# A change to a kernel

A Trainium2 kernel in Tile. Each change is traced through the code before it is run; then its result is given, and at the end why.

## The inputs

From the reference program:

~~~python
D_MODEL = 1024
BATCH = 1
SEQ = 512
DEPTH = 1
D_RNN = D_MODEL // 2
N_RNN_BLOCKS = 8
RNN_BLOCK = D_RNN // N_RNN_BLOCKS
CONV_WIDTH = 4
CONV_LEFT = 2
LRU_C = 8.0
N_ATTN_HEADS = 8
HEAD_DIM = 64
D_ATTN = N_ATTN_HEADS * HEAD_DIM
DILATED_PATTERNS = ((128, 1), (512, 4), (2048, 16))
Q_BLOCK = 128
N_BUCKETS = 32
MAX_DISTANCE = 1024
D_MIX = D_RNN + D_ATTN
D_IN = 2 * D_RNN + 3 * D_ATTN
D_FF = 4 * D_MODEL
EPS = 1e-6
NEG_INF = -1e30
kernel_name = "hybrid_rglru_dilated_attn_block"
_drawn_inputs = setup_inputs
def setup_inputs(seed: int = 0) -> dict:
    key = jax.random.key(seed)
    ks = jax.random.split(key, 24)
    f32 = jnp.float32
    def nrm(k, shape, s):
        return jax.random.normal(k, shape, f32) * s
    def gain(k, shape):
        return 1.0 + 0.02 * jax.random.normal(k, shape, f32)
    def lam(k):
        u = jax.random.uniform(k, (DEPTH, D_RNN), f32, minval=0.9, maxval=0.999)
        s = u ** (1.0 / LRU_C)
        return jnp.log(s) - jnp.log1p(-s)
    return {
        "x": jax.random.normal(ks[0], (BATCH, SEQ, D_MODEL), f32),
        "attn_norm_g": gain(ks[1], (DEPTH, D_MODEL)),
        "w_in": nrm(ks[2], (DEPTH, D_MODEL, D_IN), D_MODEL ** -0.5),
        "conv_w": nrm(ks[3], (DEPTH, CONV_WIDTH, D_RNN), CONV_WIDTH ** -0.5),
        "conv_b": nrm(ks[4], (DEPTH, D_RNN), 0.01),
        "lru_wa_fwd": nrm(ks[5], (DEPTH, N_RNN_BLOCKS, RNN_BLOCK, RNN_BLOCK), RNN_BLOCK ** -0.5),
        "lru_ba_fwd": nrm(ks[6], (DEPTH, D_RNN), 0.01),
        "lru_wx_fwd": nrm(ks[7], (DEPTH, N_RNN_BLOCKS, RNN_BLOCK, RNN_BLOCK), RNN_BLOCK ** -0.5),
        "lru_bx_fwd": nrm(ks[8], (DEPTH, D_RNN), 0.01),
        "lru_lam_fwd": lam(ks[9]),
        "lru_wa_bwd": nrm(ks[10], (DEPTH, N_RNN_BLOCKS, RNN_BLOCK, RNN_BLOCK), RNN_BLOCK ** -0.5),
        "lru_ba_bwd": nrm(ks[11], (DEPTH, D_RNN), 0.01),
        "lru_wx_bwd": nrm(ks[12], (DEPTH, N_RNN_BLOCKS, RNN_BLOCK, RNN_BLOCK), RNN_BLOCK ** -0.5),
        "lru_bx_bwd": nrm(ks[13], (DEPTH, D_RNN), 0.01),
        "lru_lam_bwd": lam(ks[14]),
        "rel_bias": nrm(ks[15], (N_BUCKETS, N_ATTN_HEADS), 0.5),
        "norm_rnn_g": gain(ks[16], (DEPTH, D_RNN)),
        "norm_attn_g": gain(ks[17], (DEPTH, D_ATTN)),
        "w_out": nrm(ks[18], (DEPTH, D_MIX, D_MODEL), D_MIX ** -0.5),
        "mlp_norm_g": gain(ks[19], (DEPTH, D_MODEL)),
        "w_up": nrm(ks[20], (DEPTH, D_MODEL, D_FF), D_MODEL ** -0.5),
        "w_down": nrm(ks[21], (DEPTH, D_FF, D_MODEL), D_FF ** -0.5),
        "final_norm_g": gain(ks[22], (D_MODEL,)),
    }
def setup_inputs(seed=0):
    import zlib
    import numpy as np
    out = dict(_drawn_inputs(seed))
    spreads = {}
    factors = {'lru_ba_fwd': 41.056,
     'lru_bx_fwd': 31.713,
     'lru_ba_bwd': 41.651,
     'lru_bx_bwd': 30.773,
     'norm_rnn_g': 74.933,
     'norm_attn_g': 79.315,
     'mlp_norm_g': 14.172,
     'final_norm_g': 22.615}
    for name, (base, spread) in spreads.items():
        noise = np.random.default_rng([zlib.crc32(name.encode()), seed]).standard_normal(out[name].shape)
        drawn = base * np.exp(spread * noise) if base else spread * noise
        out[name] = __import__('jax').numpy.asarray(drawn.astype(out[name].dtype))
    for name, factor in factors.items():
        out[name] = (out[name] * factor).astype(out[name].dtype)
    return out
~~~

## The kernel

This version passes the check below. Parts that the changes do not touch are left out, as marked.

~~~python
import math
from collections import deque
from contextlib import ExitStack
import numpy as np
import concourse.bass as bass
import concourse.tile as tile
from concourse import mybir
from concourse._compat import with_exitstack
from concourse.masks import make_identity
FT = mybir.dt.float32
FR = mybir.dt.float32r
AF = mybir.ActivationFunctionType
OP = mybir.AluOpType
P = 128
S = 512
D = 1024
KD = D // P
NH = 8
DH = 64
# ... lines 20 to 31 left out
TH = S // 2
NL = 3
WN = 160
NBC = NH * 2 * S // P
NK = TH + WN
# ... lines 37 to 39 left out
for _n, _w in (("w0", 4), ("w1", 4), ("w2", 4), ("w3", 4), ("cb", 4),
# ... lines 41 to 48 left out
QUADS = ((4, 8, 12), (0, 8, 12, 4))
ON_ACT = {(h, f, k) for h in range(2) for f in QUADS[h] if (h, f) != (0, 4) for k in ("21", "22", "t3", "t4")}
OSEQ = ("11", "s2", "s3", "s4", "21", "s1", "22")
# ... lines 52 to 78 left out
def hybrid_kernel(ctx: ExitStack, tc, xw0, xw, xn, w_in, w_v, w_out, w_up, w_dn, gates, vecs, bias, fg, out):
    nc = tc.nc
    consts = ctx.enter_context(tc.tile_pool(name="consts", bufs=1))
    big = ctx.enter_context(tc.tile_pool(name="big", bufs=1))
    stream = ctx.enter_context(tc.tile_pool(name="stream", bufs=3))
    work = ctx.enter_context(tc.tile_pool(name="work", bufs=1))
    dram = ctx.enter_context(tc.tile_pool(name="dram", bufs=1, space=bass.MemoryType.DRAM))
    psum = ctx.enter_context(tc.tile_pool(name="psum", bufs=1, space=bass.MemoryType.PSUM))
# ... lines 87 to 95 stand in the diff
        return psum.tile([P, S], FT, name=name, tag=tag, bufs={"pj": 4, "gs": 2, "et": 2}[tag])
    def f(t):
        return t.bitcast(FT)
    vt = consts.tile([P, NVEC], FT, name="vt")
    def vec(n, i):
        return vt[:, VEC[n] + i:VEC[n] + i + 1]
    epsb = consts.tile([P, 1], FT, name="epsb")
    nc.vector.memset(epsb, EPS)
    ident = consts.tile([P, P], FT, name="ident")
    make_identity(nc, ident)
    mhalf = consts.tile([P, 4], FT, name="mhalf")
    nc.gpsimd.memset(mhalf, -0.5)
    warm = consts.tile([P, 1], FT, name="warm")
    act(warm, epsb, AF.Exp)
    pwarm = ps_("pwarm", "et")
    one = nc.const_aps.tensor(1.0, [P, P], FT)
    for _ in range(8):
        nc.tensor.matmul(pwarm[:, :P], lhsT=one, rhs=one, start=True, stop=True)
    def softplus_consts():
        ts, tt = nc.gpsimd.tensor_scalar, nc.gpsimd.tensor_tensor
        lam = vt[:, VEC["lam"]:VEC["lam"] + 8]
        e8, sp, z, z2, pl = [small(n, 8) for n in ("e8", "sp8", "z8", "z28", "pl8")]
        cneg = consts.tile([P, 8], FT, name="cneg")
        chalf = consts.tile([P, 8], FT, name="chalf")
        stt(e8, lam, -1.0, lam, op0=OP.mult, op1=OP.max)
        nc.vector.tensor_scalar(sp, lam, -1.0, 0.0, op0=OP.mult, op1=OP.max)
        yield
        act(e8, e8, AF.Exp, scale=-1.0)
        yield
        nc.vector.tensor_scalar(z, e8, 2.0, None, op0=OP.add)
        nc.vector.reciprocal(z, z)
        tt(z, z, e8, op=OP.mult)
        tt(z2, z, z, op=OP.mult)
        ts(pl, z2, 1.0 / 19, 1.0 / 17, op0=OP.mult, op1=OP.add)
        for c in (15, 13, 11, 9, 7, 5, 3, 1):
            if c == 7:
                yield
            tt(pl, pl, z2, op=OP.mult)
            ts(pl, pl, 1.0 / c, None, op0=OP.add)
        tt(pl, pl, z, op=OP.mult)
        ts(pl, pl, 2.0, None, op0=OP.mult)
        tt(sp, pl, sp, op=OP.add)
        ts(cneg, sp, -LRU_C, None, op0=OP.mult)
        ts(chalf, sp, 0.5 * LRU_C, None, op0=OP.mult)
        yield cneg, chalf
    spc = softplus_consts()
    chunks = []
    chunks.extend([None] * 3)
    chunks.append(w_in[3])
    for ct in range(4, 8):
        chunks.append(w_in[ct])
    for kp in range(4):
        chunks.append(w_v[kp])
    for p in range(4):
        chunks.append(w_in[8 + p])
        chunks.append(w_in[12 + p])
    for n in range(2):
        for q in range(2):
            chunks.append(w_out[0, n, q])
    for n in OSEQ:
        chunks.append(("o", n))
    cu, cq, cd_ = {}, {}, []
    for h in range(2):
        for kind, f0 in up_steps(h):
            if kind == "n":
                cu[h, f0] = len(chunks)
                chunks.append(w_up[h * HF + f0])
            else:
                cq[h, f0, kind] = len(chunks)
                chunks.append((h, kind, f0, "u"))
# ... lines 166 to 170 left out
    C_G, C_V, C_QK, C_WO, C_WA, C_UP = 4, 8, 12, 20, 24, 31
    raws, splits = {}, {}
    st = {"rc": 0}
# ... lines 174 to 189 left out
            r = stream.tile([P, 1024], FT, name="wraw", tag="wraw", bufs=3)
            nc.sync.dma_start(r, source(chunks[i]))
            raws[i] = r
    held, swap = {}, {}
# ... lines 194 to 197 left out
    def conv_hi(i):
        if i < len(chunks):
            i = swap.get(i, i)
            hi = stream.tile([P, 1024], FR, name="whi", tag="whi", bufs=4)
            if i in ON_DVE:
                nc.vector.tensor_copy(hi, raws[i])
            else:
                act(hi, raws[i], AF.Copy)
            splits[i] = (hi,)
    remade = {}
    def remake(i):
        remade[i] = [g_("wlo", FR) for _ in range(2)]
        for n, t in enumerate(remade[i]):
            act(t, raws[i][:, n * S:(n + 1) * S], AF.Copy, scale=-1.0)
        for n, t in enumerate(remade[i]):
            nc.gpsimd.dma_start(f(t), raws[i][:, n * S:(n + 1) * S], accum_op=OP.add)
    def conv_lo(i):
        if i < len(chunks):
            i = swap.get(i, i)
            r = raws.pop(i)
            if i in remade:
                splits[i] += (remade.pop(i),)
                return
            lo = stream.tile([P, 1024], FR, name="wlo", tag="wlo", bufs=4)
            nc.vector.tensor_tensor(lo, r, f(splits[i][0]), op=OP.subtract)
            splits[i] += (lo,)
            c = chunks[i]
            if isinstance(c, tuple) and c[0] == "o":
                return
            if isinstance(c, tuple) and len(c) == 4:
# ... lines 228 to 234 left out
                elif kind in ("t2", "21"):
                    held[kind] = r
                    if len(held) == 2:
                        t = held.pop("t2")
                        nc.vector.tensor_tensor(t, t, held.pop("21"), op=OP.add)
# ... lines 240 to 243 left out
            elif isinstance(c, tuple) and c[1][0] == "s":
                nxt = {"s1": ("s2", "22"), "s2": ("s4", "21")}.get(c[1])
                if nxt:
                    nc.gpsimd.dma_start(r, wblock(c[0], nxt[1], c[2]), accum_op=OP.add)
                    raws[cd_[c[0]] + {"s2": 2 * NQ + 2 * c[2], "s4": 6 * NQ + c[2]}[nxt[0]]] = r
# ... lines 249 to 260 left out
    def mm3(o, a, b, first, last, on=False):
        nc.tensor.matmul(o, lhsT=a[0], rhs=b[0], start=bool(first), stop=False, skip_group_check=on)
        nc.tensor.matmul(o, lhsT=a[0], rhs=b[1], start=False, stop=False, skip_group_check=on)
        nc.tensor.matmul(o, lhsT=a[1], rhs=b[0], start=False, stop=bool(last), skip_group_check=on)
    gwr = {}
    def gate_load(t):
        gwr[t] = g_("gwr", shape=(P, 4 * DH))
        nc.sync.dma_start(gwr[t], gates[t])
    h_hi = big.tile([P, KD, S], FR, name="h_hi", tag="bigA")
# ... lines 270 to 276 stand in the diff
        else:
            xwt.append(work.tile([P, 1024], FT, name="tw", tag="tw", bufs=4)[:, :XW if k else XG + 3 * P])
        if k == 0:
            nc.sync.dma_start(xwt[0][:, :XG], xw0[:, :XG])
            nc.sync.dma_start(xwt[0][:, XG:], xw0[:, XG:])
            nc.gpsimd.tensor_copy(ag, xwt[0][:, S:XG])
            w03 = g_("w03")[:, :P]
            nc.sync.dma_start(w03, w_in[3][:, :P])
        else:
            nc.sync.dma_start(xwt[k], xw[k - 1])
        if k == 6:
            nc.sync.dma_start(vt, vecs)
    sqx = {}
# ... lines 290 to 296 stand in the diff
            nc.vector.tensor_scalar(h_hi[:, k, c:], x[:, c:], g, None, op0=OP.mult)
            if k == 0:
                nc.vector.tensor_copy(hi[:, :2 * P], w[:, :2 * P])
                act(hi[:, 2 * P:3 * P], w[:, 2 * P:], AF.Copy)
            else:
                nc.vector.tensor_copy(hi[:, :3 * P], w)
        else:
            act(h_hi[:, k, :], x, AF.Copy, scale=g)
            act(hi[:, :3 * P], w, AF.Copy)
        stt(h_lo[:, k, :], x, g, f(h_hi)[:, k, :], op0=OP.mult, op1=OP.subtract)
        nc.vector.tensor_tensor(lo[:, :3 * P], w, f(hi)[:, :3 * P], op=OP.subtract)
        if k == 0:
            act(hi[:, 3 * P:], w03, AF.Copy)
            nc.vector.tensor_tensor(lo[:, 3 * P:], w03, f(hi)[:, 3 * P:], op=OP.subtract)
        w3.append((hi, lo))
    def sq(k):
        sqx[k] = g_("sqx")
        act(sqx[k], xwt[k][:, :S], AF.Square)
    def addsq(k):
        nc.vector.tensor_tensor(sqx[0], sqx[0], sqx.pop(k), op=OP.add)
# ... lines 317 to 333 left out
    def wk(c, k):
        if c < 3 or (c, k) == (3, 0):
            return tuple(t[:, c * P:(c + 1) * P] for t in w3[k])
        hi, lo = splits[c]
        return (hi[:, k * P:(k + 1) * P], lo[:, k * P:(k + 1) * P])
    def fan(t, c, n, w):
        base = t[:, c:c + 1]
        return bass.AP(tensor=base.tensor, offset=base.offset, ap=[base.ap[0]] + ([[1, n]] if n > 1 else []) + [[0, w]])
    def rows_of(cols, tag):
        pr = ps_("prow", tag)
        for tt in range(4):
            nc.tensor.transpose(pr[:, tt * P:(tt + 1) * P], cols(tt), ident)
        return pr
    def rstd_cols(ssc, n):
        v = small("rv", 4)
        nc.vector.tensor_scalar(v, ssc, 1.0 / n, EPS, op0=OP.mult, op1=OP.add)
        r = consts.tile([P, 4], FT, name="rcol_%d" % st["rc"])
        st["rc"] += 1
# ... lines 352 to 358 left out
    def turned(ss, tag):
        pc = ps_("pcs", tag)
        for tt in range(4):
# ... lines 362 to 376 left out
    pxr = {t: ps_("pxr", "pj") for t in range(4)}
    for k in range(KD):
        if k < 2:
            for i, (a, b) in enumerate(((0, 0), (0, 1), (1, 0))):
# ... lines 381 to 385 left out
        for t in range(3):
            mm3(pxr[t], wk(t, k), hk(k), False, k == KD - 1)
            if k == KD - 1 and t == 0:
                sqt = turned(sqx[0], "et")
    bt = consts.tile([P, 2 * NBC], FT, name="bt")
    nbd = dram.tile([NH, 2 * S], FT, name="nbd")
    def bias_prep():
        stt(bt[:, :NBC], bt[:, :NBC], -1.0, bt[:, NBC:], op0=OP.mult, op1=OP.subtract)
        nc.gpsimd.dma_start(bass.AP(tensor=nbd.tensor, offset=nbd.offset, ap=[[NBC, P], [1, NBC]]), bt[:, :NBC])
    tws = {}
    def load_tw(h, v):
        t = work.tile([P, 1024], FT, name="tw", tag="tw", bufs=4)[:, :2 * WN + TH + P]
        b = nbd.offset + h * 2 * S
        nc.sync.dma_start(t[:, WN:WN + TH + P], bass.AP(tensor=nbd.tensor, offset=b, ap=[[1, P], [1, TH + P]]))
        k = TH - WN - v
        nc.sync.dma_start(bass.AP(tensor=t.tensor, offset=t.offset, ap=[t.ap[0], [WN + TH + P, 2], [1, WN]]),
                          bass.AP(tensor=nbd.tensor, offset=b + S + k, ap=[[1, P], [P - 1 + v - k, 2], [1, WN]]))
        tws[h, v] = t
    def by_parity(t):
        return t.rearrange("p (s n) -> p s n", s=2)
    def in_turn(t):
        return t.rearrange("p (n s) -> p s n", s=2)
    halves = (slice(0, 64), slice(64, 128))
    xc, gt, gact = {}, {}, {}
    xrt = {}
# ... lines 411 to 417 stand in the diff
        xr, c = xrt.pop(t), xc[t]
# ... lines 419 to 428 stand in the diff
    PG = ("gs", "et", "gs", "et", "pj", "pj", "pj", "gs", "et", "gs", "et", "pj", "pj", "pj", "pj", "gs")
    def lru_gates():
        tags = iter(PG)
        for t in range(4):
            for j in range(2):
                pg = [ps_("pg", next(tags)) for _ in range(2)]
                for d in range(2):
                    for b in range(2):
                        c = slice((2 * d + j) * DH, (2 * d + j + 1) * DH)
                        nc.tensor.matmul(pg[d][halves[b ^ d]], lhsT=gwr[t][halves[b], c], rhs=xc[t][halves[b]], start=True, stop=True)
                for d in range(2):
                    m = 2 * d + j
                    gact[t, m] = g_("ga")
                    act(gact[t, m], pg[d], AF.Sigmoid, bias=vec(("ba0", "bx0", "ba1", "bx1")[m], t))
    def lru_x(t):
        for m, x in ((1, xc[t]), (3, xcs.pop(t))):
# ... lines 445 to 455 stand in the diff
    def lru_sqrt(t):
        for d in range(2):
            act(gact[t, 2 * d], gact[t, 2 * d], AF.Sqrt)
    def lru_gelu(t):
        act(gt[t], gt[t], AF.Gelu_apprx_tanh)
    def scan_ops(t):
        hs = []
        def one(d):
            def pre():
                r, ix, a = gact[t, 2 * d], gact.pop((t, 2 * d + 1)), lru_a[t, d]
                stt(r, a, 1.0, r, op0=OP.add, op1=OP.mult)
                nc.vector.tensor_tensor(ix, ix, r, op=OP.mult)
                hs.append(ix)
            def run():
                r, ix, a = gact.pop((t, 2 * d)), hs.pop(), lru_a.pop((t, d))
# ... lines 471 to 474 left out
                hs.append(r)
            return [pre, run]
        ops = one(0)
        p1, r1 = one(1)
        def pre1():
            keep = hs.pop()
            p1()
            hs.append(keep)
# ... lines 483 to 497 stand in the diff
    ssy = {}
    pend = {}
    def y_sq(y, half):
        t = g_("ysq")
        act(t, y, AF.Square)
        pend.setdefault(half, deque()).append(t)
    def y_add(half):
        q = pend[half].popleft()
# ... lines 506 to 509 left out
    def y_hi(k, y):
        ycat[k] = (g_("yh", FR), g_("yl", FR))
        act(ycat[k][0], y, AF.Copy, scale=vec("yg", k))
    def y_lo(k, y):
        hi, lo = ycat[k]
        stt(lo, y, vec("yg", k), f(hi), op0=OP.mult, op1=OP.subtract)
# ... lines 516 to 520 left out
    def proj_thunks(c, tag, done, fed):
        o = {}
        def mk(k):
            def run():
                if k == 0:
                    o["p"] = ps_("pp", tag)
# ... lines 527 to 537 left out
    def weave(main, sub, first, step):
        for n, th in enumerate(main):
# ... lines 540 to 553 left out
    rstd = row_tile(rcol, "et")
# ... lines 555 to 607 left out
    gsteps = [th for t in range(4) for th in proj_thunks(C_G + t, "et" if t == 1 else "pj", gate_done(t), t > 1)]
    for n, th in enumerate(gsteps):
# ... lines 610 to 612 left out
    vtag = {0: "et", 2: "gs", 3: "gs", 1: "et"}
    vs = big.tile([P, 4, S], FT, name="vs", tag="bigC")
    steps = [(k, tt) for k in range(KD) for tt in (0, 2, 3, 1)]
    for n, (k, tt) in enumerate(steps):
        c = C_V + k // 2
        if k == 0:
            pv[tt] = ps_("pv", vtag[tt])
        hi, lo = splits[c]
        sl = slice((k % 2) * S, (k % 2 + 1) * S)
        tsl = slice(tt * P, (tt + 1) * P)
        mm3(pv[tt], (h_hi[:, k, tsl], h_lo[:, k, tsl]), (hi[:, sl], lo[:, sl]), k == 0, k == KD - 1)
        feed(c, n % 8)
        step(32 + n)
        if k == KD - 1:
            act(vs[:, tt, :], pv[tt], AF.Copy, scale=rcol[:, tt:tt + 1])
    raw, qs_ = {}, {}
    def q_evac(p, pp):
        t = raw[p, 0] = g_("qraw")
        stt(t[:, ::-1], pp, -(DH ** -0.5), rstd, op0=OP.mult, op1=OP.mult)
# ... lines 632 to 635 left out
    def s_hi(p, is_k):
        if is_k:
            pool, tag = (work, "kk") if p % 2 else (big, "bigD")
            kks[p] = pool.tile([P, 2, S + TH], FR, name="kk", tag=tag, bufs=1)
            t = kks[p][:, 0, :S]
        else:
            t = qs_[p, 0] = g_("qh", FR)
        act(t, raw[p, is_k], AF.Copy)
    def s_lo(p, is_k):
        x = raw.pop((p, is_k))
# ... lines 646 to 649 left out
        else:
            t = qs_[p, 1] = g_("ql", FR)
            nc.vector.tensor_tensor(t, x, f(qs_[p, 0]), op=OP.subtract)
    et, en, zs = {}, {}, {}
    psq = {}
    QT = ((1, 0), (1, 1), (0, 0), (0, 1))
    QSEQ = (0, 3, 1, 2)
    def att_s(p, us):
        for u in us:
            psq[p, u] = [ps_("ps", "pj" if u % 2 else "gs") for _ in range(2)]
        for i, (a, b) in enumerate(((0, 0), (0, 1), (1, 0))):
            for u in us:
                qt = QSEQ[u]
                w = {(0, 0): TH + TH - WN, (0, 1): 0, (1, 0): TH - WN, (1, 1): TH}[QT[qt]]
                for e, r in enumerate(halves):
                    nc.tensor.matmul(psq[p, u][e][:, :NK], lhsT=qs_[p, a][r, P * qt:P * qt + P], rhs=kks[p][r, b, w:w + NK], start=i == 0, stop=i == 2)
    def att_e(p, u):
        qt = QSEQ[u]
        par, far = QT[qt]
        v = int(par != far)
        if u == 0:
            en[2 * p], en[2 * p + 1] = {}, {}
            zs[p] = small("zz", 8)
        pss = psq.pop((p, u))
# ... lines 674 to 680 stand in the diff
            act(x, x, AF.Exp, scale=-1.0, bias=mn, accum_out=zs[p][:, 4 * e + qt:4 * e + qt + 1])
            en[h][qt] = t
            if u in (1, 3):
# ... lines 684 to 689 stand in the diff
        oth = [(2 * par + a, (TH + P * hj if a else P * hj)) for a in range(2)]
        return (own + oth, slice(0, NK)) if hj else (oth + own, slice(S - NK, S))
    def att_t(h, jt):
        pt = ps_("pt", "et")
        bs = list(enumerate(blocks(jt)[0]))
# ... lines 695 to 701 stand in the diff
        hj = jt % 2
        qt = blocks(jt)[0][3 if hj else 0][0]
        c = slice(NK - 32, NK) if hj else slice(S - NK, S - NK + 32)
        nc.vector.transpose(et[h, jt][:, c], en[h][qt][:, c])
        if jt == 3:
            del en[h]
    def av_parts(jt):
        par, hj = jt // 2, jt % 2
        c = blocks(jt)[1]
        if par == hj:
            return [(c, c)]
        if hj:
            return [(slice(0, TH), slice(TH, S)), (slice(TH, NK), slice(0, WN))]
        return [(slice(TH, S), slice(0, TH)), (slice(S - NK, TH), slice(S - WN, S))]
    pav, zrow = {}, {}
    zd = dram.tile([4, 32, P], FT, name="zd")
    def att_z(p):
        rz, zt = [work.tile([P, 32], FT, name=n, tag="zt", bufs=3) for n in ("rz", "zt")]
        z = zs.pop(p)
        nc.vector.reciprocal(rz.rearrange("p (e r q) -> p e r q", e=2, r=4),
                             bass.AP(tensor=z.tensor, offset=z.offset, ap=[z.ap[0], [4, 2], [0, 4], [1, 4]]))
        nc.vector.transpose(zt, rz)
        nc.sync.dma_start(bass.AP(tensor=zd.tensor, offset=zd.offset + 32 * P * p, ap=[[32, 4], [P, 32], [1, 32]]), zt)
    def att_zd(p):
        zrow[p] = g_("zrow")
        for e in range(2):
            nc.sync.dma_start(zrow[p][halves[e]], bass.AP(tensor=zd.tensor, offset=zd.offset + 32 * P * p + 4 * S * e, ap=[[0, 16], [S, 4], [1, S]]))
    def att_y(p):
        y_add(1)
    at, osum, osp, yat = {}, {}, {}, {}
    tl, tr = slice(0, TH), slice(TH, S)
    def o_tiles(n):
        if n not in osp:
            osp[n] = (g_("oh", FR), g_("ol", FR))
# ... lines 736 to 740 left out
    def o_lo(n, k):
        hi, lo = osp[n]
        c = slice(k * TH, (k + 1) * TH)
        nc.vector.tensor_tensor(lo[:, c], o_src(n, k), f(hi)[:, c], op=OP.subtract)
# ... lines 745 to 749 left out
    def o_sum(n, k):
# ... lines 751 to 754 left out
        if n == "s1":
            nc.vector.tensor_tensor(o, at[k + 2][:, tr], a[:, tr], op=OP.subtract)
        elif n == "s2":
            stt(o, a[:, tl], -1.0, osum["s1", k], op0=OP.mult, op1=OP.subtract)
        elif n == "s3":
            nc.vector.tensor_tensor(o, a[:, tl], a[:, tr], op=OP.subtract)
        else:
            stt(o, osum["s2", k], -1.0, at[k + 2][:, tl], op0=OP.mult, op1=OP.subtract)
    def o_part(w, tt, k):
        if w in ("21", "s4"):
# ... lines 765 to 774 stand in the diff
                    a = slice(64 * e, 64 * e + 64)
                    h = 2 * p + e
                    nc.tensor.matmul(pav[p][a, co], lhsT=vs[:, jt, h * DH:(h + 1) * DH], rhs=et[h, jt][:, ci],
                                     start=jt == 0 and i == 0, stop=jt == 3 and i == len(parts) - 1, skip_group_check=True)
            for e in range(2):
                del et[2 * p + e, jt]
        if 3 in jts:
            y = g_("yp")
            nc.vector.tensor_tensor(y[:, ::-1], pav.pop(p), zrow.pop(p), op=OP.mult)
            yat[p] = y
            if p == 3:
                att_a(p)
            if p != 2:
                att_q(p)
            if p < 2:
                att_a(p)
# ... lines 791 to 793 left out
        at[p] = g_("at")
        act(at[p], yat[p], AF.Copy, scale=vec("yg", 4 + p))
    def q_thunks(p, is_k, tag="pj"):
        c = C_QK + 2 * p + is_k
        o = {}
        def mk(k):
            def run():
                if k == 0:
                    o["p"] = ps_("pqk", tag)
# ... lines 803 to 808 left out
    x1, x1n = {}, {}
    def wo_thunks():
# ... lines 811 to 814 left out
        def mk(b, n, tt, k):
            def run():
                if k == 0:
                    pw[n, tt] = ps_("pwo", "pj")
                o = pw[n, tt]
                hi, lo = splits[C_WO + 2 * n + k // 2]
                sl, tsl = slice((k % 2) * S, (k % 2 + 1) * S), slice(tt * P, (tt + 1) * P)
                mm3(o, [t[:, tsl] for t in ycat[k]], (hi[:, sl], lo[:, sl]), k == 0, k == 3)
# ... lines 823 to 833 left out
        st["wo"] = lambda tt: end(1, tt)
        return [mk(b, *o) for b, o in enumerate(order)]
    KSPLIT = {7: s_hi, 8: s_lo}
    for n, th in enumerate(q_thunks(0, 0) + q_thunks(0, 1)):
# ... lines 838 to 844 left out
        for _ in range(n):
# ... lines 846 to 858 left out
    def load_x():
        xb = big.tile([P, KD, S], FT, name="x1", tag="bigA")
        ws = big.tile([P, 4, 1024], FT, name="ws", tag="bigB")
        b12, b22, b21, s1 = [ws[:, i, :] for i in range(4)]
        tt = nc.vector.tensor_tensor
        def chunk(n, t):
            raws[C_WA + OSEQ.index(n)] = t
# ... lines 866 to 870 left out
        def sum1():
            tt(s1, b12, raws[C_WA], op=OP.add)
        def sum2():
            t = work.tile([P, 1024], FT, name="tw", tag="tw", bufs=4)
            tt(t, s1, b22, op=OP.add)
            chunk("s2", t)
            t4 = work.tile([P, 1024], FT, name="tw", tag="tw", bufs=4)
            chunk("s4", t4)
            more[1].append(lambda: tt(t4, t, b21, op=OP.add))
        def sum3():
            tt(b12, b12, b22, op=OP.add)
        for n, t in (("s3", b12), ("22", b22), ("21", b21), ("s1", s1)):
# ... lines 883 to 885 left out
        more.append([x_in(1, 0)])
        more.append([w_in(b22, "22")])
        more.append([sum1, x_in(2, 0), x_in(3, 0), w_in(b21, "21")])
        more.append([sum2, x_in(0, 1)])
        more.append([sum3, x_in(1, 1)])
        more.append([x_in(2, 1), x_in(3, 1)])
        more.append([emit_dma])
        more.append([emit_dma])
        more.append([emit_dma])
# ... lines 895 to 898 left out
    def hi(t):
        return lambda: y_hi(t, yrnn[t])
    def lo(t):
        return lambda: y_lo(t, yrnn.pop(t))
# ... lines 903 to 910 left out
    plan = {(0, 0, 0): [end(0)], (0, 0, 2): [sq_(0), add], (0, 0, 3): [end(1)],
# ... lines 912 to 915 left out
            (1, 3, 0): [sq_(3)], (1, 3, 2): [hi(0)], (1, 3, 3): [add, hi(1)], (2, 0, 2): [rnn_cols],
            (2, 0, 0): [lo(0), lo(1)], (2, 0, 4): [hi(2)],
            (2, 1, 2): [hi(3)], (2, 1, 4): [lo(2)], (2, 2, 3): [lo(3)]}
    for i in range(3):
        for key, (is_k, fn) in {(0, 2): (0, s_hi), (1, 0): (0, s_lo), (2, 2): (1, s_hi), (3, 0): (1, s_lo)}.items():
            plan.setdefault((i,) + key, []).append(lambda fn=fn, a=(i + 1, is_k): fn(*a))
    def beside(*key):
        for e in plan.pop(key, ()):
            e()
    for n in range(PRE):
        if n == 0:
            s_hi(0, 1)
            s_lo(0, 1)
        fill(1)
    assert not scans
    for key, fs in (((4, 1, 2), [(att_a, 2), (o_sum, "s1", 0), (o_sum, "s2", 0), (o_sum, "s3", 0), (o_sum, "s3", 1), (o_sum, "22", 0)]),
                    ((4, 2, 0), [(o_hi, "s2", 0), (o_hi, "11", 0)]), ((4, 2, 2), [(o_lo, "s2", 0), (o_lo, "11", 0)]),
                    ((4, 3, 0), [(att_q, 2), (o_hi, "11", 1), (o_hi, "s3", 0), (o_hi, "s3", 1)]), ((4, 3, 2), [(o_lo, "11", 1), (o_lo, "s3", 0)]),
# ... lines 934 to 968 stand in the diff
                        att_y(p)
                beside(i, u, 2)
# ... lines 971 to 976 stand in the diff
    def load_t(half, n, f0):
        t = work.tile([P, 1024], FT, name="tw", tag="tw", bufs=4)
        nc.sync.dma_start(t, ublock(half, "12", f0))
        for b in {"t1": ("11",), "t2": ("11", "22"), "t3": ()}[n]:
            nc.gpsimd.dma_start(t, ublock(half, b, f0), accum_op=OP.add)
        raws[cq[half, f0, n]] = t
    hb, hm, po = {}, {}, {}
    OEND = {"11": (0, 0), "21": (0, 0), "s1": (1, 1), "22": (0, 1), "s2": (0, 1), "s3": (1, 1), "s4": (1, 0)}
    def wo_m(w, tt, k):
        b, tag = {"21": ("c", "pj"), "s1": ("b", "pj"), "22": ("b", "pj")}.get(w, ("a", "et"))
        new = w in ("11", "21", "s1")
        if new and tt == 0 and k == 0:
            po[b] = [ps_("pwo", tag) for _ in range(2)]
        hi, lo = splits[C_WA + OSEQ.index(w)]
        sl = slice(k * S, (k + 1) * S)
        mm3(po[b][tt], o_part(w, tt, k), (hi[:, sl], lo[k] if isinstance(lo, list) else lo[:, sl]), k == 0 and new, k == 1, True)
    def wo_x(w, tt):
        b = {"21": "c", "s1": "b", "22": "b"}.get(w, "a")
# ... lines 995 to 1001 stand in the diff
            hb["h"] = big.tile([P, KD, S], FR, name="h2h", tag="bigB")
            hb["l"] = [t[:, j, :] for c in ("bigC", "bigD") for t in (big.tile([P, KD // 2, S], FR, name="h2l", tag=c),) for j in range(KD // 2)]
        pt = ps_("pxt", tag)
        n, j = k // 4, k % 4
        for tt in range(4):
            nc.tensor.transpose(pt[:, tt * P:(tt + 1) * P], x1n[tt, n][:, j * P:(j + 1) * P], ident)
        act(hb["h"][:, k, :], pt, AF.Copy, scale=vec("mg", k))
        hm[k] = g_("hm")
# ... lines 1010 to 1014 left out
    att_av(3, range(4))
    fill(1)
    o_sum("s1", 1)
    o_sum("s2", 1)
    o_hi("s2", 1)
    remake(C_WA + OSEQ.index("s4"))
# ... lines 1021 to 1024 left out
    remake(C_WA + OSEQ.index("21"))
    fill(len(fillers))
    nrc = consts.tile([P, 4], FT, name="nrc")
# ... lines 1028 to 1030 left out
    BES = {w: cv(i + 3) for i, w in enumerate(OSEQ)}
    BES["11"].update({1: lambda: (o_lo("s2", 1), o_hi2(1), remake(C_WA + OSEQ.index("s1"))), 3: lambda: (st["wo"](2), o_lo2(0))})
    BES["s2"].update({1: lambda: conv_lo(C_WA + 3), 2: lambda: o_hi("s1", 1), 3: lambda: (conv_lo(C_WA + 4), o_lo2(1))})
    BES["s3"][3] = lambda: (conv_lo(C_WA + 5), st["wo"](3))
    BES["s4"].update({1: lambda: (o_lo("s1", 0), o_sum("22", 1)), 2: lambda: o_hi("22", 1)})
    BES["21"].update({1: lambda: o_lo("s1", 1), 3: lambda: conv_lo(C_WA + 7)})
    BES["s1"].update({1: lambda: (o_lo("22", 0), o_lo("22", 1), h2_t(0, "gs")), 2: lambda: h2_t(1, "gs"), 3: lambda: (conv_lo(C_WA + 8), h2_l(0))})
    BES["22"].update({1: lambda: (h2_t(2, "gs"), h2_l(1)), 2: lambda: (h2_t(3, "gs"), conv_lo(C_WA + 9)), 3: lambda: (h2_l(2), h2_l(3))})
    for w in OSEQ:
# ... lines 1040 to 1046 left out
        if w in ("s3", "s4", "21"):
            load_t(0, {"s3": "t1", "s4": "t2", "21": "t3"}[w], 4)
    h2h, h2l = hb["h"], hb["l"]
    ssn = {}
    r2 = {}
    def x1_sq(tt, n):
        s = small("ssn", 1)
        scr = g_("scr")
        act(scr, x1n[tt, n], AF.Square, accum_out=s)
        ssn[tt, n] = s
        if n == 1:
            r = consts.tile([P, 1], FT, name="r2_%d" % tt)
            nc.vector.tensor_tensor(r, ssn[tt, 0], s, op=OP.add)
            nc.vector.tensor_scalar(r, r, 1.0 / D, EPS, op0=OP.mult, op1=OP.add)
            nc.vector.reciprocal(r, r)
            r2[tt] = r
    rb, opa, opsplit, opdone = {}, {}, {}, set()
    def h2k(k):
        return (h2h[:, k, :], h2l[k])
    def up_pair(q):
        p = q % (HF // 4)
        if q < HF // 4 or not all((x, t) in rb_done for x in (p, q) for t in range(2)):
            if q >= HF // 4 or not all((p + HF // 4, t) in rb_done for t in range(2)):
                return
            q = p + HF // 4
        for n in ("s1", "s2", "s3", "22"):
            opa[n, p] = g_("as")
        a11, a21, a12, a22 = rb[p, 0], rb.pop((p, 1)), rb[q, 0], rb[q, 1]
        e, s2, s3, s4 = [opa[n, p] for n in ("s1", "s2", "s3", "22")]
        def end():
            stt(s4, s2, -1.0, a12, op0=OP.mult, op1=OP.subtract)
            opdone.add(p)
        opq.append(lambda: nc.vector.tensor_tensor(e, a22, a21, op=OP.subtract))
        opq.append(lambda: stt(s2, a11, -1.0, e, op0=OP.mult, op1=OP.subtract))
        opq.append(lambda: nc.vector.tensor_tensor(s3, a11, a21, op=OP.subtract))
        opq.append(end)
    opq = deque()
    def op_next():
        if opq:
            opq.popleft()()
    rb_done = set()
    def up_evac(ff, p):
        q, c = ff // 2, slice((ff % 2) * TH, (ff % 2 + 1) * TH)
        for t in range(2):
            if (q, t) not in rb:
                rb[q, t] = g_("a")
            act(rb[q, t][:, c], p[:, t * TH:(t + 1) * TH], AF.Relu)
        if ff % 2:
            for t in range(2):
                nc.vector.tensor_tensor(rb[q, t], rb[q, t], rb[q, t], op=OP.mult)
                rb_done.add((q, t))
            up_pair(q)
    SUMS = ("t1", "t2", "t3", "22")
    hsd = [dram.tile([P, 1024], FT, name="hsd%d" % i) for i in range(4)]
    hsum, hsp = {}, {}
    left, right = slice(0, TH), slice(TH, S)
    def h_sums(k):
# ... lines 1104 to 1107 left out
        a, b = hm.pop(k), hm.pop(k + 4)
        e, s2, s3, s4 = [hsum[n, m][:, c] for n in SUMS]
        nc.vector.tensor_tensor(e, b[:, right], a[:, right], op=OP.subtract)
        stt(s2, a[:, left], -1.0, e, op0=OP.mult, op1=OP.subtract)
        nc.vector.tensor_tensor(s3, a[:, left], a[:, right], op=OP.subtract)
        stt(s4, b[:, left], -1.0, s2, op0=OP.mult, op1=OP.subtract)
        if k % 2:
            for i, n in enumerate(SUMS):
                nc.sync.dma_start(hsd[i][:, m * S:(m + 1) * S], hsum[n, m])
    HSEQ = [(n, m) for n in ("t1", "t2", "22", "t3") for m in range(2)]
    HJ = 20
    FGP = ((0, 32, 64, 128), (0, 32, 64, 96, 128))
    def h_load(i):
        n, m = HSEQ[i]
        if i == 6:
            st["hs"] = big.tile([P, 2, S], FT, name="hs", tag="bigA")
# ... lines 1124 to 1130 stand in the diff
    def h_part(kind, k):
        if kind in SUMS:
            c = slice((k % 2) * TH, (k % 2 + 1) * TH)
            return [x[:, c] for x in hsp[kind, k // 2]]
        k, c = {"11": (k, left), "21": (k + 4, left), "t4": (k + 4, right)}[kind]
        return [h2h[:, k, c], h2l[k][:, c]]
    pend_sq = deque()
    def quad_evac(kind, f0, bank, keep, on_act):
        q = f0 // 2
        a, b, c = bank["a"], bank.get("b"), bank.get("c")
# ... lines 1141 to 1144 left out
        key = {"t3": (q + 1, 1), "21": (q, 0), "t4": (q, 1), "22": (q + 1, 0)}.get(kind)
        if key is None:
            return
        r = rb[key] = g_("a")
        if kind == "t4":
            act(r, a, AF.Relu)
        else:
            x, y = {"t3": (keep.get("t1"), a), "21": (keep.get("11"), b), "22": (keep.get("t2"), c)}[kind]
# ... lines 1153 to 1166 left out
        if on_act:
            pend_sq.append((st["step"] - (kind == "t4"), squared))
        else:
            squared()
    def a_parts(w, q):
        return {"11": lambda: rb[q, 0], "21": lambda: rb[q + HF // 4, 0], "s4": lambda: rb[q + HF // 4, 1]}.get(w, lambda: opa[w, q])()
    def a_hi(w, q):
        if w == "s1":
            t = work.tile([P, 1024], FR, name="tw", tag="tw", bufs=4)
            hi, lo = t[:, :S], t[:, S:]
        else:
            hi, lo = g_("ah", FR), g_("al", FR)
        act(hi, a_parts(w, q), AF.Copy)
        opsplit[w, q] = (hi, lo)
    def a_lo(w, q):
        hi, lo = opsplit[w, q]
        nc.vector.tensor_tensor(lo, a_parts(w, q), f(hi), op=OP.subtract)
        if w in ("s1", "s2", "s3", "22"):
            del opa[w, q]
        elif w == "11":
            del rb[q, 0]
        elif w == "21":
            del rb[q + HF // 4, 0]
        else:
            del rb[q + HF // 4, 1]
    sso, xf = {}, {}
    def fin_half(tt, n):
        s = small("sso", 1)
        scr = g_("scr")
        act(scr, x1n[tt, n], AF.Square, accum_out=s)
# ... lines 1197 to 1204 left out
    def fin(tt):
        r = rfs.pop(tt)
# ... lines 1207 to 1211 left out
        stt(o, x1n[tt, 0], r, fgt[0], op0=OP.mult, op1=OP.mult)
        nc.sync.dma_start(out_rows(tt)[:, 0:S], o)
    def fin_left(tt, p):
        x, sa, b = x1n[tt, 0], small("sso", 1), small("rf", 1)
# ... lines 1216 to 1221 left out
    def fin_right(tt, p, b):
        x, sb, r = x1n[tt, 0], small("sso", 1), small("rf", 1)
# ... lines 1224 to 1229 left out
        o = work.tile([P, D], FT, name="tw", tag="tw", bufs=4)
# ... lines 1231 to 1236 left out
    def fin_other(tt):
# ... lines 1238 to 1240 left out
        if tt == 3:
            t = work.tile([P, D], FT, name="tw", tag="tw", bufs=4)
# ... lines 1243 to 1245 left out
        nc.vector.tensor_tensor(xf[tt], x1n[tt, 1], fgt[1], op=OP.mult)
    def load_s1(half, ts, qs=range(NQ)):
        for q in qs:
# ... lines 1249 to 1252 left out
    def load_s3(half, q):
        t = work.tile([P, 1024], FT, name="tw", tag="tw", bufs=4)
        nc.sync.dma_start(t, wblock(half, "12", q))
        nc.gpsimd.dma_start(t, wblock(half, "22", q), accum_op=OP.add)
        raws[cd_[half] + 4 * NQ + 2 * q] = t
    ts = None
    nr2 = {}
    for half in range(2):
        c0, cd = cu.get((half, 0)), cd_[half]
        rb_done.clear()
        opdone.clear()
        seq = chunks[cd:cd + 7 * NQ]
        todo = deque((w, q) for _, w, q in seq)
        start = 0
        if half == 0:
            start = 3
            pu = [ps_("pu", "pj") for _ in range(start)]
            for k in range(KD):
                if k == 1:
                    for j in range(4, 8):
                        h2_t(j, "gs" if j < 6 else "et")
                        h2_l(j)
# ... lines 1275 to 1292 left out
        def scale_neg():
            nonlocal ts
            ts = big.tile([P, NQ, 1024], FT, name="ts", tag="bigA")
            for tt in range(4):
                nr2[tt] = consts.tile([P, 1], FT, name="nr2_%d" % tt)
# ... lines 1298 to 1302 left out
        def up_tile(ff, late=()):
            p = ps_("pu", "pj")
# ... lines 1305 to 1316 left out
        def up_step(kind, f0, late):
            bank, keep = banks.setdefault(f0, {}), keeps.setdefault(f0, {})
            x = {"t1": "c", "22": "c", "21": "b"}.get(kind, "a")
            if x not in bank:
                bank[x] = ps_("pu", {"a": "pj" if (half, f0) == (1, 0) else "gs", "b": "pj", "c": "et"}[x])
            c = cq[half, f0, kind]
            hi, lo = splits[c]
            for n in range(8):
                e, k = n // 4, n % 4
                sl = slice(n * P, (n + 1) * P)
                mm3(bank[x][:, e * TH:(e + 1) * TH], (hi[:, sl], lo[:, sl]), h_part(kind, k),
                    n == 0 and kind in ("11", "t1", "21"), n == 7, True)
                feed(c, n)
                if n == 3 and pend_sq and pend_sq[0][0] < st["step"] - 1:
# ... lines 1331 to 1353 left out
        qs = QUADS[half]
# ... lines 1355 to 1397 left out
        def dmm(j, dst, tt, k2, c=slice(0, S), new=False):
            _, w, q = seq[j]
            hi, lo = splits[cd + j]
# ... lines 1401 to 1416 left out
        for j in range(7 * NQ):
            _, w, q = seq[j]
# ... lines 1419 to 1483 left out
def kernel(**inputs):
# ... lines 1485 to 1524 left out
    for n, arr in arrs.items():
        feed["in_%s_dram" % n] = arr
        args.append(nc.dram_tensor("in_%s_dram" % n, arr.shape, mybir.dt.from_np(arr.dtype),
                                   kind="ExternalInput").ap())
    args.append(nc.dram_tensor("out_0_dram", (S, D), FT, kind="ExternalOutput").ap())
# ... lines 1530 to 1533 left out
~~~

## The check

Each version is built for the chip and then run in the instruction-level simulator with its race detector on. The run must end, and the outputs must be finite and agree with the reference within bounds. A version can fail by a data race, a semaphore race, a deadlock, NaN or inf, wrong values, a read of memory that it has not written, or a refusal by the build. The simulator fills memory that was never written with NaN and refuses most reads of bytes that still belong to an earlier tile. Tile gives a tile its slot at its first write; tiles of one tag take their slots in the order in which the code first writes them, while other ready work may be reordered; a deadlock over slots is found when the kernel is built. The race detector takes semaphore waits and drains, with what follows from them, as order. Queue order serves between TensorE's matmuls and transposes, except in the row-tile case below; on another engine it does not order a compute instruction's write after an earlier compute instruction's read, whatever the distance. It also counts as data races, when nothing orders them, two engines on one PSUM bank and 32-partition quadrant, reads included; two matmuls from different row tiles of one tiling mode into one bank and quadrant; and two Pool instructions in which different Q7 cores both read or both write the same 16 partitions, the cores being counted from each operand's start partition. A wait on an engine's compute instruction covers its earlier compute instructions. Most reads of SBUF or PSUM bytes last written under another tensor's name are refused, padding included.

## Change 1, to the kernel above

~~~diff
--- before.py
+++ after.py
@@ -87,9 +87,13 @@
     ctx.enter_context(tc.manual_schedule(engines={nc.tensor.engine, nc.scalar.engine, nc.vector.engine, nc.gpsimd.engine}))
     act = nc.scalar.activation
     stt = nc.vector.scalar_tensor_tensor
-    NG = 42
+    NG = 25
     def g_(name, dt=FT, shape=(P, S)):
         return work.tile(list(shape), dt, name=name, tag="g", bufs=NG)
+    def box(name, dt=FT):
+        return work.tile([P, 8, S], dt, name=name, tag="g8", bufs=2)
+    def twin(name):
+        return work.tile([P, 2, S], FT, name=name, tag="g2", bufs=2)
     def small(name, w):
         return work.tile([P, w], FT, name=name, tag="sm%d" % w, bufs=8)
     def ps_(name, tag):
@@ -270,7 +274,7 @@
     h_lo = big.tile([P, KD, S], FR, name="h_lo", tag="bigB")
     XW, XG = S + 3 * P, S + KD
     ag = consts.tile([P, KD], FT, name="ag")
-    xwt, w3 = [], []
+    xwt, w3, w3b = [], [], []
     for k in range(KD):
         if 4 <= k < 7:
             xwt.append(stream.tile([P, 1024], FT, name="wraw", tag="wraw", bufs=3)[:, :XW])
@@ -290,7 +294,9 @@
     def cvx(k):
         x, w = xwt[k][:, :S], xwt[k][:, S if k else XG:]
         g = ag[:, k:k + 1] if k else xwt[0][:, S:S + 1]
-        hi, lo = g_("w3h", FR), g_("w3l", FR)
+        if k == 0:
+            w3b.extend([box("w3h", FR), box("w3l", FR)])
+        hi, lo = [t[:, k, :] for t in w3b]
         if k < 2:
             c = (2 * P, 3 * P)[k]
             act(h_hi[:, k, :c], x[:, :c], AF.Copy, scale=g)
@@ -411,7 +417,9 @@
     def conv_a(t, pp):
         xr = g_("xr")
         nc.vector.tensor_tensor(in_turn(xr), by_parity(pp), by_parity(rstd), op=OP.mult)
-        c = g_("xc")
+        if t == 0:
+            xcb.append(box("xc"))
+        c = xcb[0][:, t, :]
         act(c, xr, AF.Identity, scale=vec("w2", t), bias=vec("cb", t))
         xrt[t], xc[t] = xr, c
     def conv_b(t):
@@ -419,10 +427,9 @@
         stt(c[:, 2:], xr[:, :S - 2], vec("w0", t), c[:, 2:], op0=OP.mult, op1=OP.add)
         stt(c[:, 1:], xr[:, :S - 1], vec("w1", t), c[:, 1:], op0=OP.mult, op1=OP.add)
         stt(c[:, :S - 1], xr[:, 1:], vec("w3", t), c[:, :S - 1], op0=OP.mult, op1=OP.add)
-        xcs[t] = swapped("xcs", c)
-    xcs = {}
-    def swapped(name, t):
-        o = g_(name)
+        xcs[t] = swapped(xcb[0][:, 4 + t, :], c)
+    xcs, xcb = {}, []
+    def swapped(o, t):
         for b in range(2):
             nc.sync.dma_start(o[halves[1 - b]], t[halves[b]])
         return o
@@ -445,11 +452,13 @@
             o = gact[t, m]
             nc.vector.tensor_tensor(o, o, x, op=OP.mult)
         del gwr[t], xc[t]
-    lru_a, lru_t = {}, {}
+    lru_a, lab = {}, []
     def lru_exp(t):
+        if not lab:
+            lab.append(box("la"))
         for d in range(2):
             r = gact[t, 2 * d]
-            a = g_("la")
+            a = lab[0][:, 2 * t + d, :]
             act(a, r, AF.Exp, scale=cneg[:, d * 4 + t:d * 4 + t + 1])
             act(r, r, AF.Tanh, scale=chalf[:, d * 4 + t:d * 4 + t + 1])
             lru_a[t, d] = a
@@ -483,15 +492,15 @@
             hs[0], hs[1] = hs[1], hs[0]
         def keep_hs():
             r1()
-            hs[1] = swapped("hs", hs[1])
+            hs[1] = swapped(g_("hs"), hs[1])
             scanned[t] = hs
         return ops + [pre1, keep_hs]
     scanned = {}
     def scan_ops_end(t):
         def both():
             hs, g = scanned.pop(t), gt.pop(t)
-            nc.vector.tensor_tensor(hs[0], hs[0], hs[1], op=OP.add)
-            nc.vector.tensor_tensor(by_parity(g), by_parity(g), in_turn(hs[0]), op=OP.mult)
+            nc.gpsimd.tensor_tensor(hs[0], hs[0], hs[1], op=OP.add)
+            nc.gpsimd.tensor_tensor(by_parity(g), by_parity(g), in_turn(hs[0]), op=OP.mult)
             yrnn[t] = g
         return both
     ycat = {}
@@ -674,7 +683,7 @@
         c0 = (WN + P) * far
         for e in range(2):
             h = 2 * p + e
-            t = g_("e")
+            t = ez[far][:, e, :] if p < 3 or u < 2 else g_("e")
             mn = small("mn", 1)
             x = t[:, :NK] if far else t[:, S - NK:]
             nc.vector.tensor_tensor_reduce(x, pss[e][:, :NK], tws[h, v][:, c0:c0 + NK], 1.0, 3.0e38, OP.add, OP.min, mn)
@@ -684,6 +693,25 @@
                 del tws[h, v]
         if u == 3:
             del qs_[p, 0], qs_[p, 1], kks[p]
+    ez = [twin("e") for _ in range(2)]
+    nc.gpsimd.memset(ez[0][:, :, :S - NK], 0.0)
+    nc.gpsimd.memset(ez[1][:, :, NK:], 0.0)
+    POS = (0, 2, 3, 1)
+    turn, eb = {}, {}
+    def at_(t, off, *dims):
+        return bass.AP(tensor=t.tensor, offset=t.offset + off, ap=[list(t.ap[0])] + [list(d) for d in dims])
+    def att_d(p, u):
+        if u == 0:
+            turn[p] = box("turn")
+        qt = QSEQ[u]
+        nc.vector.transpose(at_(turn[p], P // 4 * POS[qt], [P, 8], [1024, 4], [1, 32]), ez[QT[qt][1]])
+    def att_m(p):
+        t, b = turn.pop(p), box("ett")
+        t, b = [x.rearrange("p (a c) n -> p a (c n)", c=2) for x in (t, b)]
+        for i in range(4):
+            for j in range(4):
+                nc.sync.dma_start(b[32 * j:32 * j + 32, i, :], t[32 * i:32 * i + 32, j, :])
+        eb[p] = b
     def blocks(jt):
         par, hj = jt // 2, jt % 2
         own = [(2 * (1 - par) + a, (P * hj if a else TH + P * hj)) for a in range(2)]
@@ -695,7 +723,9 @@
         bs.pop(3 if jt % 2 else 0)
         for i, (qt, k) in bs:
             nc.tensor.transpose(pt[:, i * P:(i + 1) * P], en[h][qt][:, k:k + P], ident)
-        t = et[h, jt] = g_("ett")
+        if "t" not in et:
+            et["t"] = box("ett")
+        t = et[h, jt] = et["t"][:, 4 * (h % 2) + jt, :]
         c = slice(bs[0][0] * P, (bs[2][0] + 1) * P)
         act(t[:, c], pt[:, c], AF.Copy)
     def att_c(h, jt):
@@ -765,10 +795,32 @@
             c = slice((w == "s4") * TH + tt * P, (w == "s4") * TH + (tt + 1) * P)
             return [t[:, c] for t in osp[k]]
         return [t[:, k * TH + tt * P:k * TH + (tt + 1) * P] for t in osp[w]]
+    def ev_parts(p, e, jt):
+        b, o = eb[p], pav[p][64 * e:64 * e + 64]
+        h0 = 1 - jt % 2
+        for n, qs in enumerate(((0, 3), (1, 2))):
+            c = 512 * e + P * (jt if n == 0 else (jt + 2) % 4) + 64 * n
+            d = P * (qs[1] - qs[0])
+            if jt not in qs:
+                yield at_(b, c, [1024, 4], [1, 64]), at_(o, P * qs[0], [32, 4], [d, 2], [1, 32])
+            else:
+                a0 = 3 * h0
+                yield at_(b, c + 1024 * a0, [1, 64]), at_(o, P * qs[0] + 32 * a0, [d, 2], [1, 32])
+                k = 1 - qs.index(jt)
+                a1 = 1 - h0
+                yield at_(b, c + 1024 * a1 + 32 * k, [1024, 3], [1, 32]), at_(o, P * qs[k] + 32 * a1, [1, 96])
     def att_av(p, jts):
         if 0 in jts:
-            pav[p] = ps_("pav", "gs" if p else "pj")
-        for jt in jts:
+            pav[p] = ps_("pav", "gs" if p == 3 else "et")
+        if p < 3:
+            for jt in jts:
+                for i, parts in enumerate(zip(ev_parts(p, 0, jt), ev_parts(p, 1, jt))):
+                    for e, (x, o) in enumerate(parts):
+                        h = 2 * p + e
+                        nc.tensor.matmul(o, lhsT=vs[:, jt, h * DH:(h + 1) * DH], rhs=x,
+                                         start=jt == 0 and i == 0, stop=jt == 3 and i == 2, skip_group_check=True)
+            del eb[p]
+        for jt in jts if p == 3 else ():
             parts = av_parts(jt)
             for i, (ci, co) in enumerate(parts):
                 for e in range(2):
@@ -934,35 +986,33 @@
                     ((4, 3, 4), [(att_y, 2), (o_lo, "s3", 1), (o_hi2, 0), (o_hi, "s1", 0), (o_hi, "22", 0)])):
         plan[key] = [op(*a) for a in fs]
     FILL = {(3, 0): (1, 1, 1, 0), (3, 1): (1, 1, 1, 0), (3, 2): (1, 1, 1, 0), (4, 0): (0, 1, 0, 0), (4, 1): (0, 1, 0, 1), (4, 2): (0, 1, 0, 0), (4, 3): (0, 1, 0, 0)}
-    AVS = {(2, 2): (0,), (4, 0): (1, 2)}
+    AVS = {(1, 2): (0,), (2, 2): (1,), (3, 2): (2,)}
     with tc.manual_schedule(engines={nc.sync.engine}):
         for i in range(5):
             for u in range(4):
                 if i < 4:
-                    if i == 2 and u == 2:
-                        att_av(0, range(4))
+                    for p in AVS.get((i, u), ()):
+                        att_av(p, range(4))
                     if u % 2 == 0:
                         att_s(i, (u, u + 1))
                     if u == 2 and i < 3 or u == 0 and i:
                         for e in range(2):
                             load_tw(2 * (i + u // 2) + e, u // 2)
-                if i >= 1:
+                if i == 4:
                     att_t(2 * i - 2, u)
                     att_t(2 * i - 1, u)
                 if i < 4:
                     att_e(i, u)
-                if i >= 1:
+                if i == 4:
                     att_c(2 * i - 2, u)
                     att_c(2 * i - 1, u)
                 if u == 0 and i >= 1:
                     att_z(i - 1)
-                for p in AVS.get((i, u), ()) if i == 4 else ():
-                    att_av(p, range(4))
                 beside(i, u, 0)
                 fill(FILL.get((i, u), (1, 1, 1, 1))[0])
                 beside(i, u, 1)
                 fill(FILL.get((i, u), (1, 1, 1, 1))[1])
-                if u == (1 if i == 4 else 2) and i >= 1:
+                if u == 1 and i >= 1:
                     att_zd(i - 1)
                 for p in AVS.get((i, u), ()):
                     if p != 2:
@@ -971,6 +1021,10 @@
                 fill(FILL.get((i, u), (1, 1, 1, 1))[2])
                 beside(i, u, 3)
                 fill(FILL.get((i, u), (1, 1, 1, 1))[3])
+                if i < 3:
+                    att_d(i, u)
+                    if u == 3:
+                        att_m(i)
                 add_x()
                 beside(i, u, 4)
     assert not plan and not more
@@ -995,7 +1049,9 @@
         i, n = OEND[w]
         g = 2 * i + tt
         if w in ("s4", "21", "s1", "22"):
-            x1n[g, n] = g_("x1n")
+            if n == 0 and tt == 0:
+                st["x1n"] = twin("x1n")
+            x1n[g, n] = g_("x1n") if n else st["x1n"][:, tt, :]
         stt(x1n.get((g, n), x1[g, n]), po[b][tt], (nrc if n else rc[1])[:, g:g + 1], x1[g, n], op0=OP.mult, op1=OP.add)
     def h2_t(k, tag):
         if not hb:
@@ -1124,7 +1180,10 @@
         hsum[n, m] = st["hs"][:, i - 6, :] if i >= 6 else g_("hs")
         nc.sync.dma_start(hsum[n, m], hsd[SUMS.index(n)][:, m * S:(m + 1) * S])
     def h_hi(n, m):
-        hsp[n, m] = (g_("hh", FR), g_("hl", FR))
+        i = HSEQ.index((n, m))
+        if i == 0:
+            st["hp"] = [box("hh", FR), box("hl", FR)]
+        hsp[n, m] = tuple(t[:, i, :] for t in st["hp"])
         act(hsp[n, m][0], hsum[n, m], AF.Copy)
     def h_lo(n, m):
         nc.vector.tensor_tensor(hsp[n, m][1], hsum.pop((n, m)), f(hsp[n, m][0]), op=OP.subtract)
~~~

### Trace

1. Hunks in order.
- `NG` 42 to 25; new `box` (tag g8, [P, 8, 512], 16 KiB, two slots) and `twin` (tag g2, [P, 2, 512], 4 KiB, two slots).
- `w3h`/`w3l` become slices of two boxes.
- `xc` and `xcs` share one box; `swapped` takes its target.
- `la` becomes a box.
- `scan_ops_end` moves from Vector to Pool.
- `att_e` writes `ez[far]`, except p=3 with u 2, 3; two memsets; new `att_d`, `att_m`.
- `att_t` writes a shared `ett` box; `att_av` gets a p<3 path through `ev_parts`; `pav` takes tag et for p<3.
- `AVS`, `att_zd` and the `att_t`/`att_c` calls move.
- `x1n` for n=0 becomes twins; `hh`/`hl` become two boxes.

2. Space. Old g: 42*2048 = 86016. New: 25*2048 + 2*16384 + 2*4096 = 51200 + 32768 + 8192 = 92160, so 6144 more. Printed tiles: bigA 16384, bigB 16384, bigC 8192, bigD 8192, wraw 12288, whi 16384, wlo 16384, tw 16384, kk 6144. With 92160 this gives 208896. The usable amount in the Trainium skill's SBUF page is about 208 KiB = 212992, leaving 4096. Printed small tiles are ident 512, bt 512, zt 384, `sm` tags about 768, and the constants about 900, near 3 KiB. `NVEC`, `row_tile` and `fgt` are in left-out lines. The total cannot be closed, but the printed part fits.

3. w3 boxes. k=0 creates both; k=0..7 use `t[:, k, :]`. `hi[:, :3 * P]` is written for each k, and `hi[:, 3 * P:]` only for k=0. `wk` reads columns up to 3P, and the fourth block only when `(c, k) == (3, 0)`. Nothing unwritten is read.

4. g8 slot order: w3h, w3l, xc, la, turn0, ett0, turn1, ett1, turn2, ett2, ett for p=3, hh, hl, then hh and hl again for half 1. Two slots. xc and la need the pxr matmuls done, which come earlier. turn0 is written by `att_d(0,0)`; the scans are issued before, as `assert not scans` shows, and `lru_x` precedes them. turn1 needs turn0 free: `att_m(0)` reads it after (0,3), and the transpose at (1,0) waits only on DMAs. ett1 is written after (1,3) and needs ett0, last read by `att_av(0)` at (1,2). ett2 comes after (2,3) and needs ett1, read at (2,2). The p=3 box at (4,0) takes turn2's slot. hh needs ett2, read at (3,2), and hl needs the p=3 box, read in `att_av(3, range(4))`. No cycle. Python references kept in lists do not hold slots, since `xwt` keeps "tw" tiles while `load_tw` reuses that tag.

5. g2: two `e` twins, then one `x1n` twin at s4 and one at 21, the only words with n=0 in that branch. The `e` twins are last read by `att_t`/`att_c` at i=4, before those. Closed.

6. Does `att_d` read unwritten columns? S-NK = 96. ez[0] is written at 96: and memset on :96; ez[1] is written at :416 and memset on 416:. Both e are covered, and far picks the same tile in `att_e` and in `ez[QT[qt][1]]`. All 1024 columns have a writer.

7. Layout of turn. Input column block 16e + 4g + r goes to offset 128(4e+g) + 1024r + 32 POS. Output partition 32B+jj holds key 128g+32r+jj of query 32B+qi. Largest offset: 896+3072+96+31 = 4095, in bounds. The four u fill POS 0, 1, 2, 3 (qt 0, 3, 1, 2), so the tile is full before `att_m`. There `b[32*j.., i]` takes `t[32*i.., j]`: partition becomes 32r+jj, the key in block g, and the outer index the query block B. Each DMA's partitions lie on dim 0.

8. Which g belongs to jt? Window starts: qt0 96, at t[96]: unrotated. qt3 0: unrotated. qt1 256 at t[0]: rotated by 256. qt2 352 at t[96]: rotated. So g = jt for 0, 3 and (jt+2)%4 for 1, 2, exactly `c`. The old `blocks(3)` gives qt0 384, qt1 128, qt2 128, qt3 384: g 3, 1, 1, 3. Agreement.

9. Partial blocks. jt=0, qs (0,3): h0=1, a0=3; 64 columns for B=3 go to 96 and 480; then k=1, B 0..2 of qt3 go to 384..479. Omitted: qt0, B 0..2. `att_c` used only columns 96..127 of that block, so the same part was dropped. jt=1, qs (1,2): g=3, a0=0; k=1, qt2 from 256+32. jt=3, qs (0,3): a0=0, then qt0 B 1..3 from 32; qt3 beyond B=0 dropped, as with NK=416. jt=2: g=0, a0=3, k=0, qt1 B 0..2. The B kept has zeros on uncomputed keys. Each jt yields 2+1 = 3 parts, matching `i == 2`.

10. PSUM. First part jt=0, i=0 has start for each e, on quadrants 0-1 and 2-3 respectively. First_mm clears the bank's bits in those quadrants; later parts overwrite or add. Different e never share a quadrant. By the end of jt=1 every column range is written. Full 128-row operands use one row tile. Output is fp32 within one bank; moving counts 256, 64, 96 match output counts.

11. Is `zrow` ready? `att_zd(p)` at (p+1, 1) precedes `att_av(p)` at (p+1, 2). `att_q` for p 0, 1, 3 precedes `att_y`; p=2 keeps its plan entries at (4,1,2), (4,3,0), (4,3,4). `pav` on et is released by the y product; att_t needs et only from i=4. Scores at (i,2) take gs and pj, so no bank is shared.

12. p=3: u 0, 1 use ez and u 2, 3 use g tiles; `att_t` reads `en[h][qt]` blocks within written windows. The `ett` index 4*(h%2)+jt runs 0..7. Closed.

13. Pool adds in `scan_ops_end`: all operands SBUF, full partitions, cores aligned; the second reads the first's output in the same cores, and Tile adds waits.

14. g with 25 slots. At the gates: 16 gact, 4 gt, 4 gwr, rstd is at most 25, while gwr[t] frees after its matmuls. The attention phase loses the ett and most e tiles; the last phase loses 16 hh/hl and 4 x1n. Full lifetimes lie partly in left-out lines, so this stays a residual risk.

15. `h_hi` creates its boxes at i=0, `HSEQ[0]`; its callers are in left-out lines. Each slice is written before `h_lo` and `h_part` read it.

16. Weighing: no fault found. The riskiest new access is the matmul reading `eb[p]` in permuted order, closed by `c = 512 * e + P * (jt if n == 0 else (jt + 2) % 4) + 64 * n`. Residual risks, in order: a slot deadlock on g, then space. The forecast is a pass.

Verdict before the run: it passes the check (chance of passing: 75 in 100).

### Result

The version deadlocked.

~~~text
DeadlockException: Deadlock detected!
Tile hs_3780 (needed by I-3781, InstDMACopy from kernel.py::1181) is waiting for a slot of tag 'bigA' of pool 'big' (bufs=1); all of that tag's slots are held by ts_2730.
Tile wraw_3053 (needed by I-3054, InstDMACopy from kernel.py::195) is waiting for a slot of tag 'wraw' (without tag= or offset=, a tile's tag is its name) of pool 'stream' (bufs=3); all of that tag's slots are held by wraw_2804, wraw_2911, wraw_2985.
Tile a_3032 (needed by I-3033, InstTensorTensor from kernel.py::1212) is waiting for a slot of tag 'g' of pool 'work' (bufs=25); all of that tag's slots are held by a_2308, a_2322, a_2522, a_2564, a_2598, a_2704, a_2745, a_2815, a_2847, a_2956, as_2901, as_2902, as_2903, as_2904, as_2975, as_2976, as_2977, as_2978, v_2882, v_2924, v_3000, x1n_2065, x1n_2094, x1n_2109, x1n_2138.
If the tiles on a line above must be live at the same time, raise bufs= for their tag or give some of them another tag.
  line 1589, in kernel: with _tile.TileContext(nc) as tc:
~~~

## Why change 1 failed

Another version passed the same check. Against the failing version:

~~~diff
--- before.py
+++ after.py
@@ -1051,7 +1051,9 @@
         if w in ("s4", "21", "s1", "22"):
             if n == 0 and tt == 0:
                 st["x1n"] = twin("x1n")
-            x1n[g, n] = g_("x1n") if n else st["x1n"][:, tt, :]
+            if w == "s1" and tt == 0:
+                st["x1k"] = work.tile([P, 3, S], FT, name="x1n", tag="kk", bufs=1)
+            x1n[g, n] = st["x1n"][:, tt, :] if n == 0 else g_("x1n") if g == 1 else st["x1k"][:, g and g - 1, :]
         stt(x1n.get((g, n), x1[g, n]), po[b][tt], (nrc if n else rc[1])[:, g:g + 1], x1[g, n], op0=OP.mult, op1=OP.add)
     def h2_t(k, tag):
         if not hb:
@@ -1116,7 +1118,7 @@
             nc.vector.tensor_scalar(r, r, 1.0 / D, EPS, op0=OP.mult, op1=OP.add)
             nc.vector.reciprocal(r, r)
             r2[tt] = r
-    rb, opa, opsplit, opdone = {}, {}, {}, set()
+    rb, opa, opsplit, opdone, opb = {}, {}, {}, set(), []
     def h2k(k):
         return (h2h[:, k, :], h2l[k])
     def up_pair(q):
@@ -1125,8 +1127,10 @@
             if q >= HF // 4 or not all((p + HF // 4, t) in rb_done for t in range(2)):
                 return
             q = p + HF // 4
-        for n in ("s1", "s2", "s3", "22"):
-            opa[n, p] = g_("as")
+        if not opb:
+            opb.append(box("as"))
+        for n, m in enumerate(("s1", "s2", "s3", "22")):
+            opa[m, p] = opb[0][:, 4 * n + p, :] if n < 2 else g_("as")
         a11, a21, a12, a22 = rb[p, 0], rb.pop((p, 1)), rb[q, 0], rb[q, 1]
         e, s2, s3, s4 = [opa[n, p] for n in ("s1", "s2", "s3", "22")]
         def end():
@@ -1182,8 +1186,8 @@
     def h_hi(n, m):
         i = HSEQ.index((n, m))
         if i == 0:
-            st["hp"] = [box("hh", FR), box("hl", FR)]
-        hsp[n, m] = tuple(t[:, i, :] for t in st["hp"])
+            st["hl"] = box("hl", FR)
+        hsp[n, m] = (g_("hh", FR), st["hl"][:, i, :])
         act(hsp[n, m][0], hsum[n, m], AF.Copy)
     def h_lo(n, m):
         nc.vector.tensor_tensor(hsp[n, m][1], hsum.pop((n, m)), f(hsp[n, m][0]), op=OP.subtract)
@@ -1320,6 +1324,7 @@
         c0, cd = cu.get((half, 0)), cd_[half]
         rb_done.clear()
         opdone.clear()
+        opb.clear()
         seq = chunks[cd:cd + 7 * NQ]
         todo = deque((w, q) for _, w, q in seq)
         start = 0
~~~

The change cuts `NG = 42` to `NG = 25`, 17 slots fewer. For the MLP it moves out only the four n=0 `x1n` tiles and the 16 `hh`/`hl` tiles. In this version `hh` and `hl` carry tag g8, so the message cannot list them among the holders of g. How many of the 16 were live at this point, and so how much relief their move gave, depends on left-out lines. `ts` holds bigA while the later `hs` waits for it, which puts the stall in half 0.

The 25 holders are 10 `a`, 8 `as`, 3 `v` and 4 `x1n`. A pair from `up_pair` keeps four `as` tiles and three `a` tiles until `a_lo` drops them. The `x1n` tiles are needed until the final norm. `a_3032` needs one more slot. Likely the work that would free one comes later in the fixed order; those lines are left out. The waits on `wraw` and bigA are likely consequences.

The repair puts three n=1 `x1n` tiles under tag kk and the `s1`/`s2` `as` tiles in a g8 box. Of the holders in the message that removes 3 + 4 = 7. `hh` returns to g so that g8's two slots can serve `as` and `hl`; any `hh` tiles live at that point take back some of the seven slots. Also, `opb.clear()` makes a new box per half. This is a real cure of the shortage. The deciding rule, that a tile waits until its tag has a free slot, comes from the message and the check's description.

On a chip. The build stops while the instructions are being ordered, so no program exists and nothing reaches a chip.

The trace in hindsight. Step 14 went wrong. It credited "the last phase loses 16 hh/hl and 4 x1n" against the cut without asking whether those tiles were live at the MLP's peak, and then left the count as "a residual risk".

The printed code allows a count. `D_FF` of 4096 is 32 blocks of 128, 16 per half, so `HF // 4` is 4 pairs. `up_pair` calls `g_("as")` four times per pair and pops one of four `rb` tiles, leaving seven. If all four pairs finish before the down products consume them, that is 28, and the four n=1 `x1n` tiles make 32, above 25 before any `v`. With the four n=0 `x1n` tiles that were in g before the change it is 36, still within 42. The repair's eight `as` and three `x1n` moved out would leave 21 of the 32. This full-peak case is not run; the stall came with two pairs complete.

Step 5 checked only the twins' order and never asked where the n=1 tiles stay. Step 16 did rank a g deadlock first among the risks, but weighed it too lightly.

To carry over. When a change lowers a shared tag's `bufs` because some tiles moved elsewhere, count the live tiles of each phase and subtract only the moved tiles that were live in that phase.
